# A change to a kernel

A Trainium2 kernel in Tile. Each change is traced through the code before it is run; then its result is given, and at the end why.

## The inputs

From the reference program:

~~~python
D_MODEL = 2048
BATCH = 1
SEQ = 512
DEPTH = 1
PLE_DIM = 256
A_HEADS = 16
A_KV_GROUPS = 4
A_REP = A_HEADS // A_KV_GROUPS
HEAD_DIM = 64
A_WIDTH = A_HEADS * HEAD_DIM
A_KV_WIDTH = A_KV_GROUPS * HEAD_DIM
CMP_LEN = 32
CMP_STRIDE = 16
CMP_RATIO = CMP_LEN // CMP_STRIDE
SEL_BLOCK = 64
SEL_TOP_N = 16
WINDOW = 512
Q_BLOCK = 128
FORCE_BONUS = 1000.0
B_WIDTH = D_MODEL // 2
B_GROUPS = 8
B_GROUP_DIM = B_WIDTH // B_GROUPS
B_CHUNK = 128
N_BRANCHES = 2
NEG = -1e30
EPS = 1e-6
IN_SPLITS = [A_WIDTH,
             6 * A_KV_WIDTH,
             3 * A_HEADS,
             A_WIDTH,
             2 * B_WIDTH,
             B_WIDTH,
             N_BRANCHES * D_MODEL]
IN_WIDTH = int(sum(IN_SPLITS))
SPLIT_IDX = [int(c) for c in np.cumsum(IN_SPLITS)[:-1]]
kernel_name = "hybrid_nsa_gmlp_gated_block"
_drawn_inputs = setup_inputs
def setup_inputs(seed: int = 0) -> dict:
    key = jax.random.key(seed)
    ks = jax.random.split(key, 24)
    f32 = jnp.float32
    nrm = lambda k, shape, sc: jax.random.normal(k, shape, f32) * sc
    L = DEPTH
    return {
        "x": nrm(ks[0], (BATCH, SEQ, D_MODEL), 1.0),
        "p": nrm(ks[1], (DEPTH, BATCH, SEQ, PLE_DIM), 1.0),
        "norm_g": 1.0 + nrm(ks[2], (L, D_MODEL), 0.05),
        "w_in": nrm(ks[3], (L, D_MODEL, IN_WIDTH), D_MODEL ** -0.5),
        "cmp_pe_k": nrm(ks[4], (L, CMP_LEN, HEAD_DIM), 0.1),
        "cmp_w1_k": nrm(ks[5], (L, CMP_LEN, HEAD_DIM, HEAD_DIM), (CMP_LEN * HEAD_DIM) ** -0.5),
        "cmp_w2_k": nrm(ks[6], (L, HEAD_DIM, HEAD_DIM), HEAD_DIM ** -0.5),
        "cmp_pe_v": nrm(ks[7], (L, CMP_LEN, HEAD_DIM), 0.1),
        "cmp_w1_v": nrm(ks[8], (L, CMP_LEN, HEAD_DIM, HEAD_DIM), (CMP_LEN * HEAD_DIM) ** -0.5),
        "cmp_w2_v": nrm(ks[9], (L, HEAD_DIM, HEAD_DIM), HEAD_DIM ** -0.5),
        "ln_v_g": 1.0 + nrm(ks[10], (L, B_WIDTH), 0.05),
        "ln_v_b": nrm(ks[11], (L, B_WIDTH), 0.02),
        "sgu_w": nrm(ks[12], (L, B_GROUPS, B_CHUNK, B_CHUNK), B_CHUNK ** -0.5),
        "sgu_b": 1.0 + nrm(ks[13], (L, B_GROUPS, B_CHUNK), 0.05),
        "w_up_a": nrm(ks[14], (L, A_WIDTH, D_MODEL), A_WIDTH ** -0.5),
        "w_up_b": nrm(ks[15], (L, B_WIDTH, D_MODEL), B_WIDTH ** -0.5),
        "w_out": nrm(ks[16], (L, D_MODEL, D_MODEL), D_MODEL ** -0.5),
        "w_ple": nrm(ks[17], (L, PLE_DIM, D_MODEL), PLE_DIM ** -0.5),
        "w_ple_gate": nrm(ks[18], (L, D_MODEL, D_MODEL), D_MODEL ** -0.5),
        "final_g": 1.0 + nrm(ks[19], (D_MODEL,), 0.05),
    }
def setup_inputs(seed=0):
    import zlib
    import numpy as np
    out = dict(_drawn_inputs(seed))
    spreads = {}
    factors = {'norm_g': 2.693,
     'cmp_pe_k': 8.0,
     'cmp_w1_k': 4.451,
     'cmp_w2_k': 4.421,
     'cmp_pe_v': 21.044,
     'ln_v_g': 8.0,
     'ln_v_b': 33.621,
     'sgu_b': 6.026}
    for name, (base, spread) in spreads.items():
        noise = np.random.default_rng([zlib.crc32(name.encode()), seed]).standard_normal(out[name].shape)
        drawn = base * np.exp(spread * noise) if base else spread * noise
        out[name] = __import__('jax').numpy.asarray(drawn.astype(out[name].dtype))
    for name, factor in factors.items():
        out[name] = (out[name] * factor).astype(out[name].dtype)
    return out
~~~

## The kernel

This version passes the check below. Parts that the changes do not touch are left out, as marked.

~~~python
import math
from collections import deque
from contextlib import ExitStack
from functools import partial
import numpy as np
import concourse.bass as bass
import concourse.tile as tile
from concourse import mybir
from concourse._compat import with_exitstack
from concourse.masks import make_identity
F32 = mybir.dt.float32
F32R = mybir.dt.float32r
# ... lines 13 to 19 left out
D = 2048
TT = S // P
KT = D // P
# ... lines 23 to 84 left out
def kernel_body(ctx: ExitStack, tc: tile.TileContext, x, p, norm_g, w_in,
# ... lines 86 to 95 left out
    stream = ctx.enter_context(tc.tile_pool(name="stream", bufs=3))
# ... lines 97 to 110 left out
    edge = ctx.enter_context(tc.tile_pool(name="edge", bufs=1, side="right"))
    steps = edge.tile([P, 56], F32, name="pad_r")
    ob_h = acts.tile([P, 8, S], F32R, name="ob_h")
    ob_l = acts.tile([P, 8, S], F32R, name="ob_l")
    actp = ctx.enter_context(tc.tile_pool(name="actp", bufs=1, side="right"))
# ... lines 116 to 141 left out
    def flush():
        todo = list(deferred)
        deferred.clear()
        for f in todo:
            f()
    def high(hi, src, scale=None):
        if scale is None:
            nc.scalar.copy(hi, src)
        else:
            nc.scalar.mul(hi, src, scale)
    def low(hi, lo, src, scale=None):
        if scale is None:
            nc.vector.tensor_tensor(out=lo, in0=src, in1=hi.bitcast(F32), op=ALU.subtract)
        else:
            nc.vector.scalar_tensor_tensor(out=lo, in0=src, scalar=scale, in1=hi.bitcast(F32),
                                           op0=ALU.mult, op1=ALU.subtract)
    def split(hi, lo, src, scale=None, later=False):
        high(hi, src, scale)
        if later:
# ... lines 161 to 164 left out
    background = deque()
    rings = {"raw": 3, "b11": 4, "b12": 4, "T": 9, "x": 9, "a": 9, "c": 9}
    ring_loads = {tag: [] for tag in rings}
    last_sub, before, spots = [], [], {}
# ... lines 169 to 192 left out
    def add_job(job):
# ... lines 194 to 197 left out
        if job.kind == "S":
            half, c2 = job.kt // 2, job.c2
            ld = {}
            if job.sums:
                for p, j in products(job):
                    c, k = {"1": (job.c0, 0), "2": (job.c0, half), "3": (c2, half)}.get(p, (0, 0))
# ... lines 204 to 208 left out
            if job.reload:
                first = [("b11", 0), ("b12", 0)] + [(t, j) for j in range(1, half // 2) for t in ("b12", "b11")]
                for tag, j in first + [(t, j) for t in ("b22", "b11'", "b21") for j in range(half // 2)]:
                    c, k = (job.c0, c2)[tag[2] == "2"], half * (tag[1] == "2") + 2 * j
# ... lines 213 to 219 left out
            groups = [[(tag, j) for j in range(half // 2) for tag in tags] for tags in
# ... lines 221 to 223 left out
            for group in groups:
                for tag, j in group:
                    c, k = (job.c0, c2)[tag[2] == "2"], half * (tag[1] == "2") + 2 * j
# ... lines 227 to 245 left out
    raw, parts = {}, {}
# ... lines 247 to 249 left out
    def load_to(i):
        while state["loads"] <= min(i, len(loads) - 1):
            tag, src, n, cols = loads[state["loads"]]
            if tag == "raw":
                t = stream.tile([P, n, cols], F32, tag="raw", name="raw")
# ... lines 255 to 267 left out
            if tag == "T":
                nc.gpsimd.dma_start(t, wide_weights(jobs[-1], "b11", 4 + state["T"]), accum_op=ALU.add)
# ... lines 270 to 319 left out
    def split_to(i, more=1, lows=True):
# ... lines 321 to 347 left out
        while state["low"] <= min(i, state["high"] - 1):
# ... lines 349 to 369 left out
            if job.wide is not None and k == "6":
                nc.gpsimd.dma_start(raw[ld["b12", n]], wide_weights(job, "b21", n), accum_op=ALU.add)
# ... lines 372 to 380 left out
    def slow_one():
        if slow:
            if state["step"] is not None:
                i = state["step"] = (state["step"] + 1) % 16
                nc.scalar.copy(steps[:, i:i + 1], eps_t)
                nc.gpsimd.tensor_copy(steps[:, 16 + i:17 + i], steps[:, i:i + 1])
            slow.popleft()()
    def pop():
# ... lines 389 to 393 left out
        while state["due"] >= 1:
            state["due"] -= 1
            if background:
                background.popleft()()
# ... lines 398 to 442 left out
    def gemm():
        si = 0
        for job in jobs:
# ... lines 446 to 448 left out
            if job.kind == "S":
                sets = {}
                quad["spare"] = {"o": "g", "g": "o", "s": "o", "t": "o"}[job.banks[0]]
                half = job.kt // 2
# ... lines 453 to 559 left out
    def run_behind():
        todo = list(lows_behind)
        lows_behind.clear()
# ... lines 563 to 577 left out
    def h_chunk(c, temps, homes):
# ... lines 579 to 612 left out
        return [partial(whole, "b", hi_t), partial(whole, "a", lo_t), s1, s2, s3, s4]
# ... lines 614 to 621 left out
    def final_kv(t, c, o, src):
        if o is None:
# ... lines 624 to 626 left out
            nc.scalar.copy(o, src)
        b = 0 if c else 1
        kv_rows[b, t] = o
        split(vt[:, b, t, :, 0:HD], vt[:, b, t, :, HD:], o[:, 256:].rearrange("p (g d) -> p g d", g=GROUPS), later=True)
        if t == 3 and not b or b and t == 1:
            later(partial(turn_k, b, t // 2))
        if t == 3:
            later(lambda: deferred.append(partial(turn_k, b, b)))
    def turn_k(b, hf):
        ps = bank("o", "ps_kt")
# ... lines 637 to 641 left out
        for a in range(2):
            for e in range(2):
                nc.scalar.copy(ob_h[rows[e], kk(b, 2 * a + e), sl], ps[rows[e], a * 256:a * 256 + 256])
        def lows():
# ... lines 646 to 650 left out
            if not b and not hf:
                deferred.append(partial(twin_keys, 0))
# ... lines 653 to 660 left out
    def evac_vcg(ps):
        for t in range(TT):
            nc.scalar.copy(vc_rows["t"][:, t], ps[t][:, :256])
        behind.append(lambda: evac_gates(ps))
    def evac_gates(ps):
        for t in range(TT):
            nc.scalar.activation(gates[:, t], ps[t][:, 256:304], AF.Tanh, scale=0.5)
        deferred.append(lambda: nc.vector.tensor_scalar(
            out=gates.rearrange("p t c -> p (t c)"), in0=gates.rearrange("p t c -> p (t c)"), scalar1=1.0, scalar2=0.5,
            op0=ALU.add, op1=ALU.mult))
    def turn_vc(a):
        ps = bank("s", "ps_vct")
# ... lines 673 to 675 left out
    qs, held = {}, []
    def evac_q(ft):
        def f(ps):
            pair = ring((0, 3, 2)[ft % 3], F32R)
            for hh in range(2):
# ... lines 681 to 686 left out
                (held if state["slot"] in ((2, 3), (4, 3)) else deferred).append(partial(low, q[a], q[b], ps[a], sc))
# ... lines 688 to 696 left out
    def evac_za(ft):
        def f(ps):
            halves = [slice(a, a + 256) for a in (256, 0) if (ft, a) in half_done]
            if halves:
                t = tmp_pool["p"].tile([P, S], F32, tag=tmp_pool["tag"], name="zt", bufs=tmp_pool["n"])
            else:
                t = o32[:, ft]
                half_done.update(((ft, 0), (ft, 256)))
            nc.scalar.activation(t, ps, AF.Tanh, scale=0.5)
            def gate():
                nc.vector.scalar_tensor_tensor(out=t, in0=t, scalar=1.0, in1=ps, op0=ALU.add, op1=ALU.mult)
                for sl in halves:
                    nc.gpsimd.tensor_tensor(out=o32[:, ft, sl], in0=o32[:, ft, sl], in1=t[:, sl], op=ALU.mult)
                if len(halves) == 1:
                    a = 256 - halves[0].start
                    nc.gpsimd.tensor_copy(o32[:, ft, a:a + 256], t[:, a:a + 256])
                    half_done.add((ft, a))
                if halves:
                    o32_complete(ft, len(halves))
            deferred.append(gate)
        return f
    xs, ys = ("g", "g", "s", "s"), ("t", "t", "o", "o")
    zs = "t", "t", "g", "g"
    tok = None
    def evac_c(which, a):
        def f(ps):
            th, tl = (tok[:, :, which, i] for i in range(2))
            src = ps.rearrange("p (n o e) -> p e o n", n=NCMP, o=8)
            halves = slice(0, 64), slice(64, 128)
            part = [(halves[e], halves[r], 2 * a + r, e) for r in range(2) for e in range(2)]
            for dst, srow, g, e in part:
                nc.scalar.copy(th[dst, :, g, :NCMP], src[srow, e])
            def rest(i):
                for dst, srow, g, e in part[2 * i:2 * i + 2]:
                    nc.vector.tensor_tensor(out=tl[dst, :, g, :NCMP], in0=src[srow, e],
                                            in1=th[dst, :, g, :NCMP].bitcast(F32), op=ALU.subtract)
                if not i:
                    lows_behind.append(partial(rest, 1))
            lows_behind.append(partial(rest, 0))
        return f
    pl_in, ple_t = {}, {}
    dram = ctx.enter_context(tc.tile_pool(name="dram", bufs=1, space=bass.MemoryType.DRAM))
    spill = dram.tile([S, D], F32, name="spill")
    o32_dram = dram.tile([P, 8, S], F32, name="o32_d")
    hsum_dram = {p: dram.tile([P, 8, S], F32R, name="hsum" + p) for p in "563"}
    oa_dram = dram.tile([P, 7, 2, 4, 256], F32R, name="oa_d")
    ob_dram = dram.tile([P, 7, 2, 4, 256], F32R, name="ob_d")
    up_sums = [{p: dram.tile([P, 4, 512], F32, name=f"t{p}{i}") for p in "5674"} for i in range(2)]
    h3_dram = dram.tile([P, 8, S], F32R, name="h3_d")
    out_sums = [{p: dram.tile([P, 8, 512], F32, name=f"o{p}{i}") for p in "5674"} for i in range(2)]
    gate_sums = dram.tile([P, 8, 2, 512], F32, name="g7")
    ws_dram = dram.tile([P, 8, P], F32, name="ws_d")
    def evac_ple(cg):
        def f(ps):
# ... lines 751 to 759 stand in the diff
    for cg in range(4):
        job = Job(f"pl{cg}", "N", w_ple, 512 * cg, 512, 2, lambda k: (pl_in["h"][:, k], pl_in["l"][:, k]),
                  evac_ple(cg), (xs, ys)[cg % 2])
        if cg == 0:
            job.per_load = 1
        add_job(job)
    def kc_job(a):
        add_job(Job(f"kc{a}", "T", w_in, C_KV + 128 * a, 128, KT, h_act, evac_c(0, a)))
    kc_job(0)
    add_job(Job("vcg", "N", w_in, ((slice(0, 256), C_KV + 256), (slice(256, 304), C_G)), 304, KT, h_act, evac_vcg,
                ("o", "o", "t", "t")))
    kc_job(1)
    def q_job(ft):
        add_job(Job(f"q{ft}", "T", w_in, C_Q + 128 * ft, 128, KT, h_act, evac_q(ft)))
    def z_job(ft):
        add_job(Job(f"za{ft}", "T", w_in, C_ZA + 128 * ft, 128, KT, h_act, evac_za(ft)))
    phase_b_units = 16 * 14
    u_dram, vn_dram, zb_dram = (dram.tile([S, 1024], F32, name=n) for n in ("u_d", "vn_d", "zb_d"))
    mix = {}
    def block(t, c):
        return slice(t * P, t * P + P), slice(c, c + 512)
    def later(f):
        deferred.append(lambda: deferred.append(f))
    def part_act(p, k, t):
        sl = slice(t * P, t * P + P)
        if p in "124":
            k, sl = k + 8 * (p != "1"), slice(t * P + 256 * (p == "4"), t * P + 256 * (p == "4") + P)
            return act_h(k, sl), act_l(k, sl)
        if p == "7":
            sl = slice(t * P + 256, t * P + 256 + P)
            return act_h(k, sl), act_l(k, sl)
        return sum_part(p, k, sl), sum_part(p, k, slice(t * P + 256, t * P + 256 + P))
    def kv_act(p, k, t):
        if p != "7":
            return part_act(p, k, t)
        return tuple(ob_h[:, k, t * P + o:t * P + o + P] for o in (0, 256))
    def evac_quad(final, place=None, tiles=True, then=None, negate=False):
        keep = {}
        def e(p, ps):
            if p in "156":
                tag, pool, bufs = {"1": ("s1", quad["pool"], 2), "5": ("hi", stream, 4), "6": ("lo", stream, 3)}[p]
                keep[p] = [pool.tile([P, 512], F32, tag=tag, name="keep" + p, bufs=bufs) for _ in range(2)]
                for t in range(2):
                    nc.scalar.copy(keep[p][t], ps[t])
                if then:
                    then(p, keep[p][1])
            elif p in "372":
                other, row, c = {"3": ("6", 0, 512), "7": ("5", 2, 512), "2": ("1", 0, 0)}[p]
                for t in range(2):
                    o = keep[other][t]
                    if place:
                        o = place(row + t, c)
                        if negate and c:
                            nc.vector.scalar_tensor_tensor(out=o, in0=ps[t], scalar=-1.0, in1=keep[other][t],
                                                           op0=ALU.mult, op1=ALU.subtract)
                        else:
                            nc.vector.tensor_tensor(out=o, in0=ps[t], in1=keep[other][t], op=ALU.add)
                        if final:
                            later(lambda o=o: final(o, o))
                        continue
                    if then and p == "7":
                        copy = quad["pool"].tile([P, 512], F32, tag="s1", name="copy7", bufs=2)
                        nc.scalar.copy(copy, ps[t])
                        def rest(o=o, t=t, copy=copy):
                            nc.vector.tensor_tensor(out=o, in0=copy, in1=o, op=ALU.add)
                            later(lambda: final(row + t, c, o, o))
                        deferred.append(rest)
                        continue
                    nc.vector.tensor_tensor(out=o, in0=ps[t], in1=o, op=ALU.add)
                    later(lambda o=o, t=t: final(row + t, c, o, o))
                if then:
                    then(p, keep[other][1])
            else:
                for t in range(2):
                    if place:
                        (final or nc.scalar.copy)(place(2 + t, 0), ps[t])
# ... lines 836 to 850 left out
    def final_u(t, c, o, src):
        nc.scalar.activation(o, src, AF.Gelu_apprx_tanh)
        later(lambda: nc.gpsimd.dma_start(u_dram[block(t, c)], o))
    def u_then(p, o):
        if p not in "12":
            return
        nc.scalar.copy(small[:, 73:74], eps_t)
# ... lines 858 to 867 left out
    def final_vn(t, c, o, src):
        nc.scalar.activation(o, src, AF.Gelu_apprx_tanh)
        def rest():
            nc.vector.bn_stats(bst[:, t, c // 512], o)
            nc.gpsimd.dma_start(vn_dram[block(t, c)], o)
        later(rest)
    def final_zb(t, c, o, src):
        g = mix["pool"].tile([P, 512], F32, tag="v", name="g", bufs=2)
        nc.scalar.activation(g, src, AF.Tanh, scale=0.5)
        def rest():
            nc.vector.scalar_tensor_tensor(out=o, in0=g, scalar=1.0, in1=src, op0=ALU.add, op1=ALU.mult)
            nc.gpsimd.dma_start(zb_dram[block(t, c)], o)
        deferred.append(rest)
# ... lines 881 to 886 left out
    gate_dram = [dram.tile([S, D], F32, name=f"gate{n}") for n in range(2)]
# ... lines 888 to 892 left out
    for q, (c, n) in enumerate(((0, 0), (0, 1), (1024, 0), (1024, 1))):
        add_job(Job(f"m{q}", "S", w_in, C_M + D * n + c, 512, KT, part_act, evac_quad(final_gate(n, c)),
# ... lines 895 to 908 left out
    def gate_a(cg, t):
        o = parts_of["h"][cg][:, t]
        nc.vector.scalar_tensor_tensor(out=o, in0=parts_of["l"][cg][:, t], scalar=1.0, in1=o,
                                       op0=ALU.add, op1=ALU.mult)
    def final_up(i):
        def f(t, c, o, src):
            g, m = (parts_of[n][2 * i + c // 512] for n in "lh")
            nc.vector.scalar_tensor_tensor(out=g[:, t], in0=g[:, t], scalar=1.0, in1=src, op0=ALU.add, op1=ALU.mult)
            if not c:
                f = lambda: add(m[:, t], m[:, t], g[:, t])
                for _ in range(i * (1 + t // 2)):
                    f = partial(deferred.append, f)
                deferred.append(f)
            elif t % 2:
                nc.gpsimd.dma_start(m[:, t - 1:t + 1], g[:, t - 1:t + 1], accum_op=ALU.add)
        return f
    for i in range(2):
        add_job(Job(f"ua{i}", "S", w_up_a, 1024 * i, 512, 8, slot_act(oa_slot), evac_quad(None, lambda t, c, i=i: place_up_a(t, 1024 * i + c), negate=True),
                    (("o", "t", "s"), ("g", "t", "s"))[i]))
    for i in range(2):
        add_job(Job(f"ub{i}", "S", w_up_b, 1024 * i, 512, 8, slot_act(ob_slot), evac_quad(final_up(i), tiles=False),
                    (("o", "t", "s"), ("g", "t", "s"))[i], sums=up_sums[i]))
    x_tiles = {}
    x2_dram = dram.tile([S, D], F32, name="x2_d")
    x2t_dram = dram.tile([P, 2, 4, S], F32R, name="x2t_d")
    s3x_dram = dram.tile([P, 2, 8, 256], F32R, name="s3x_d")
    def add_x(cg, t, src):
        o = x_tiles[cg][t]
        nc.vector.tensor_tensor(out=o, in0=o, in1=src, op=ALU.add if cg in (0, 3) else ALU.subtract)
    def evac_out(p, ps):
        added = {"1": 0, "2": 0, "7": 2, "4": 2, "6": 2}.get(p)
        negated = {"1": 0, "7": 2, "5": 2, "3": 0}.get(p)
        for t in range(2 if negated is not None else 0):
            o = stream.tile([P, 512], F32, tag="hi", name="term", bufs=4)
            nc.scalar.mul(o, ps[t], -1.0)
            nc.gpsimd.dma_start(x2_dram[block(negated + t, 512)], o, accum_op=ALU.add)
        for t in range(2 if added is not None else 0):
            add_x(0, added + t, ps[t])
        if p == "4":
            later(lambda: store_x2(0))
    add_job(Job("wo0", "S", w_out, 0, 512, KT, part_act, evac_out, ("t", "g", "s", "o"), order=LATE, bank_of=LATE_BANK,
                sums=out_sums[0]))
    add_job(Job("wo2", "S", w_out, 1536, 512, KT, part_act,
                evac_quad(lambda t, c, o, src: add_x(2 if c else 3, t, src), tiles=False), ("o", "t", "s"), c2=1024,
                sums=out_sums[1]))
    f_tiles, x2_tiles, sg_tiles = {}, {}, {}
    ss = small[:, 48:64].rearrange("p (t c) -> p t c", t=TT)
    def place(tag, dtype):
        return actp.tile([P, 4, S], dtype, tag=tag, name="p_" + tag)
    homes = {}
    def home(p, c):
        return homes[p, c].rearrange("p a s -> p (a s)").rearrange("p (h k s) -> p h k s", h=2, k=4)
    def gate_act(p, k, t):
        sl = slice(t * P, t * P + P)
        return tuple(home(p, k // 4)[:, i, k % 4, sl] for i in range(2))
    row_tiles = {}
    def wide_rows(name):
# ... lines 966 to 974 stand in the diff
            return wide_rows(n + q)[:, t]
        def tanh():
            for t in range(2):
                nc.scalar.activation(of("sg", t), of("sg", t), AF.Tanh, scale=-0.5 if half else 0.5)
        def squares(t):
# ... lines 980 to 989 stand in the diff
                tag, pool, n = ("s1", quad["pool"], 2) if p == "6" and cb else ("lo", stream, 3) if p == "6" else ("hi", stream, 4)
                o = keeps[p, cb, t] = pool.tile([P, 512], F32, tag=tag, name="keep" + p, bufs=n)
                nc.scalar.copy(o, ps[t])
            return
        if p in "137":
            q, other = {"1": "a2", "3": "b6", "7": "c5"}[p]
# ... lines 996 to 1002 stand in the diff
    def finish_last(t, cb, ps):
        cols = slice(512 * cb, 512 * cb + 512)
        x2, ple = (wide_rows(n)[:, t, cols] for n in ("xd", "pled"))
        sg = stream.tile([P, 512], F32, tag="hi", name="sg", bufs=4)
        nc.scalar.activation(sg, ps, AF.Tanh, scale=0.5)
        def add_on():
            ple_add(x2, ple, sg)
            nc.scalar.activation(sg, x2, AF.Square, scale=D ** -0.5, accum_out=ss[:, 2 + t, 2 * cb:2 * cb + 1])
        if cb:
            add_on()
        else:
            deferred.append(add_on)
    rest = small[:, 64:68]
    half_power = small[:, 76:78]
    nc.gpsimd.memset(half_power, -0.5)
    def mean_to(t, n):
        r = rest[:, t:t + n]
        nc.vector.tensor_reduce(out=r, in_=ss[:, t:t + n, 0:2], axis=AX.X, op=ALU.add)
        nc.vector.tensor_scalar(out=r, in0=r, scalar1=EPS, scalar2=None, op0=ALU.add)
    def root(o):
        nc.gpsimd.tensor_tensor(out=o, in0=o, in1=half_power[:, :o.shape[1]], op=ALU.pow)
    def put_row(t, half):
        o, r = wide_rows("x" + "ab"[half])[:, t], rest[:, t:t + 1]
        if half:
            nc.vector.scalar_tensor_tensor(out=o, in0=o, scalar=r, in1=f_tiles["fg"][:, 1024:], op0=ALU.mult, op1=ALU.mult)
        else:
            nc.scalar.mul(o, o, r)
        nc.sync.dma_start(out[t * P:t * P + P, 1024 * half:1024 * half + 1024], o)
    def weigh_rows(q, t, cols=slice(1024)):
        sl = wide_rows("x" + q)[:, t, cols]
        g = 1024 * quads[q][1]
        nc.vector.tensor_tensor(out=sl, in0=sl, in1=f_tiles["fg"][:, g:g + cols.stop], op=ALU.mult)
    def end_row(ps, t):
        row = 2 + t
        rs = rest[:, row:row + 1]
        mean_to(row, 1)
        finish_last(t, 1, ps)
        last, second = t == 1, slice(512, 1024)
        xc, xd = wide_rows("xc")[:, t], wide_rows("xd")[:, t]
        o = stream.tile([P, 512], F32, tag="lo", name="weighed", bufs=3) if last else xd[:, second]
        if last:
            nc.vector.tensor_tensor(out=o, in0=xd[:, second], in1=f_tiles["fg"][:, second], op=ALU.mult)
        nc.vector.tensor_tensor(out=rs, in0=rs, in1=ss[:, row, 2:3], op=ALU.add)
        root(rs)
        def place(c, n):
            return out[row * P:row * P + P, c:c + n]
        if last:
            nc.scalar.mul(xd[:, :512], xd[:, :512], rs)
            nc.scalar.dma_start(place(0, 512), xd[:, :512])
        def finish(o, c):
            if last:
                nc.vector.tensor_scalar(out=o, in0=o, scalar1=rs, scalar2=None, op0=ALU.mult)
            else:
                g = f_tiles["fg"][:, c:c + o.shape[1]]
                nc.vector.scalar_tensor_tensor(out=o, in0=o, scalar=rs, in1=g, op0=ALU.mult, op1=ALU.mult)
            nc.sync.dma_start(place(c, o.shape[1]), o)
        if last:
            finish(xc, 1024)
            finish(o, 512)
# ... lines 1062 to 1068 stand in the diff
    run = gemm()
    with tc.tile_pool(name="xin", bufs=4, side="right") as xin:
        xt = [xin.tile([P, D], F32, tag="xt", name=f"xt{t}") for t in range(TT)]
        pl_in["out"] = xin.tile([P, 4, TT, 512], F32, name="ple", bufs=1)
        p_nat = xin.tile([P, TT, 256], F32, name="p_nat", bufs=1)
        pl_in["h"], pl_in["l"] = ob_h[:, 0:2], ob_l[:, 0:2]
        sq = ob_h[:, 4:8].rearrange("p f t -> p (f t)")
        g_row = xin.tile([P, P], F32, name="g_row", bufs=1)
        nc.gpsimd.memset(g_row, 0.0)
        g_col = xin.tile([P, KT], F32, name="g_col", bufs=1)
        st = xin.tile([P, TT, 2], F32, name="st", bufs=1)
        order = xin.tile([P, 1], F32, name="order", bufs=1)
        nc.sync.dma_start(p_nat, p.rearrange("(t p) c -> p t c", p=P))
        nc.gpsimd.dma_start(g_row[:KT], norm_g.rearrange("(k p) -> k p", p=P))
        load_to(2)
        for t in range(TT):
            nc.sync.dma_start(xt[t], x[t * P:t * P + P])
            if t in (1, 2):
                load_to(2 + t)
        spin = bank("o", "ps_spin")
        def keep_busy(n):
            for _ in range(n):
                nc.tensor.matmul(spin[:, :P], ident, ident, start=True, stop=True)
        def stats(t):
            nc.scalar.activation(sq, xt[t], AF.Square, accum_out=st[:, t, 0:1])
            nc.scalar.activation(st[:, t, 1:2], st[:, t, 0:1], AF.Sqrt, bias=eps_t, scale=1.0 / D)
        def scale(t):
            nc.vector.reciprocal(st[:, t, 0:1], st[:, t, 1:2])
            nc.vector.tensor_scalar(out=xt[t], in0=xt[t], scalar1=st[:, t, 0:1], scalar2=None, op0=ALU.mult)
        banks = {}
        def turn(k):
            b = banks[k] = bank("ssggssttoossttoo"[k], "ps_x")
            for t in range(TT):
                nc.tensor.transpose(b[:, t * P:t * P + P], xt[t][:, k * P:k * P + P], ident)
        def turned(k):
            split(act_h(k), act_l(k), banks[k], g_col[:, k:k + 1])
        keep_busy(8)
        state["more"] = 0
        for j in range(2):
            b = bank("t", "ps_p")
            for t in range(TT):
                nc.tensor.transpose(b[:, t * P:t * P + P], p_nat[:, t, j * P:j * P + P], ident)
            if j == 0:
                for t in range(2):
                    nc.vector.tensor_copy(pl_in["h"][:, j, t * P:t * P + P], b[:, t * P:t * P + P])
                split_to(j, 0)
                nc.scalar.copy(pl_in["h"][:, j, 2 * P:], b[:, 2 * P:])
                low(pl_in["h"][:, j], pl_in["l"][:, j], b)
            else:
                split(pl_in["h"][:, j], pl_in["l"][:, j], b)
# ... lines 1119 to 1160 left out
    quad["ring"] = ph_r.enter_context(tc.tile_pool(name="ring", bufs=1))
    def weight_sum(job, q, p, first, second):
        ks = slice(2 * q, 2 * q + 2)
        o = job.sums[p][:, ks]
        def of(name):
            if name in job.sums:
                return job.sums[name][:, ks]
            return weights(job, ks.start + job.kt // 2 * (name[1] == "2"), 2, job.c2 if name[2] == "2" else job.c0)
        return [lambda: nc.gpsimd.dma_start(o, of(first)),
                lambda: nc.gpsimd.dma_start(o, of(second), accum_op=ALU.add)]
    slow.extend(lambda r=slice(t * P, t * P + P): nc.gpsimd.dma_start(x2_dram[r, 512:1024], x[r, 512:1024]) for t in range(TT))
    summed = [j for j in jobs if j.sums]
    for group in (summed[0:2], summed[2:3], summed[3:4]):
        for p, first, second in (("5", "b12", "b11"), ("7", "b22", "b12"), ("6", "7", "b11"), ("4", "6", "b21")):
            chains = [weight_sum(job, q, p, first, second) for job in group for q in range(job.kt // 4)]
            for step in range(2):
                slow.extend(c[step] for c in chains)
    gate_parts = [("b22", "b12", u) for u in range(8)]
    for n in range(2):
        slow.extend(lambda i=i, u=q[2], name=q[n], kw={"accum_op": ALU.add} if n else {}:
# ... lines 1181 to 1196 left out
    with tc.tile_pool(name="cmp", bufs=1) as cmp:
# ... lines 1198 to 1219 left out
        for c in range(4):
            background.extend(h_chunk(c, lambda: [o32[:, i].rearrange("p (a t) -> p a t", a=2) for i in range(4)],
                                      {"5": ob_h, "6": ob_l, "3": vt_flat}))
            if c == 1:
                background.extend(lambda n=n, c=c: split(*(w1t[i][n][:, :, c.start // 8 ^ n] for i in "hl"), w1r[n][:, c])
                                  for n in range(2) for c in (slice(0, 8), slice(8, 16)))
        background.append(lambda: [state.update(pops=0.5), background.extend(
            stores["3"] + stores["6"])])
        for _ in range(5):
            background.popleft()()
# ... lines 1230 to 1233 left out
        for n in range(2):
            src = b[:, n * NCMP:(n + 1) * NCMP].rearrange("p (s o e) -> p e o s", s=2, o=8)
            for e, rows in enumerate((slice(0, 64), slice(64, 128))):
                h, l = (tok[rows, :, n, i, 0, NCMP:] for i in range(2))
                high(h, src[rows, e])
                deferred.append(partial(low, h, l, src[rows, e]))
# ... lines 1240 to 1253 left out
        for n, (rows, other) in enumerate(sides):
            for m in range(8):
# ... lines 1256 to 1260 left out
                if m == 7:
                    nc.tensor.matmul(hid[n][:, :2 * width], wh, both, start=False, stop=True)
                    nc.scalar.copy(moved_b[rows], hid[n][other, :2 * width])
                    nc.scalar.copy(moved_a[rows], hid[n][rows, width:2 * width])
                if m % 4 == 3:
                    fill(1)
        quad["b12"].append(partial(ring, 2, F32))
# ... lines 1268 to 1279 left out
        nc.scalar.activation(t, y, AF.Tanh, scale=0.5)
        nc.vector.scalar_tensor_tensor(out=y, in0=t, scalar=1.0, in1=y, op0=ALU.add, op1=ALU.mult)
        for r in range(4):
            nc.vector.tensor_scalar(out=h[:, :, r], in0=y, scalar1=0.5, scalar2=None, op0=ALU.mult)
# ... lines 1284 to 1301 left out
    quad["pool"] = ph_x.enter_context(tc.tile_pool(name="quad0", bufs=1))
    load_next()
    finish("kv")
    assert not background
# ... lines 1306 to 1324 left out
    slots = []
# ... lines 1326 to 1329 left out
    def scores(s):
# ... lines 1331 to 1347 left out
        for hh, o in enumerate(outs):
            h = 2 * ft + hh
            pt = att.tile([P, S], F32, tag="prob", name="prob", bufs=6)
            for j in range(len(br)):
                nc.vector.tensor_tensor_reduce(
                    out=pt[:, j * n:j * n + n], in0=o[:, j], in1=b0[:, 512 - n:], scale=-SLOPE[h], scalar=3.0e38,
                    op0=ALU.add, op1=ALU.min, accum_out=st[:, 0, j, hh:hh + 1])
            pts.append(pt)
        def exps():
            for hh in range(2):
                for j in range(len(br)):
                    sl = pts[hh][:, j * n:j * n + n]
                    nc.scalar.activation(sl, sl, AF.Exp, bias=st[:, 0, j, hh:hh + 1], scale=-1.0,
                                         accum_out=st[:, 1, j, hh:hh + 1])
# ... lines 1362 to 1364 left out
    def weigh(s):
# ... lines 1366 to 1369 left out
        for hh in range(2):
            for j in range(nb):
                sl = pts[hh][:, j * n:j * n + n]
                gate = 16 * (1 + br[j]) + 2 * ft + hh
                nc.vector.tensor_scalar(out=sl, in0=sl, scalar1=st[:, 1, j, hh:hh + 1],
                                        scalar2=gates[:, i, gate:gate + 1], op0=ALU.mult, op1=ALU.mult)
# ... lines 1376 to 1386 left out
    def transpose_probs(s, bi):
# ... lines 1388 to 1399 left out
        split(hi[:, :w], lo[:, :w], b[:, :w], later=True)
# ... lines 1401 to 1417 left out
    def fold(ft, hf):
# ... lines 1419 to 1424 left out
        nc.scalar.copy(t[0:64], o[64:128, :, 0])
        nc.scalar.copy(t[64:128], o[0:64, :, 1])
        def add():
# ... lines 1428 to 1430 left out
            if gated:
                nc.gpsimd.tensor_tensor(out=dst, in0=dst, in1=tf, op=ALU.mult)
# ... lines 1433 to 1437 left out
    def cmp_scores(g, a):
# ... lines 1439 to 1445 left out
        nc.scalar.copy(t[halves[a], 0], b[halves[1 - a]])
        if a:
            nc.scalar.copy(t[halves[a], 1], b[halves[a]])
        deferred.append(partial(add, t[halves[a], 0], t[halves[a], 0], t[halves[a], 1] if a else b[halves[a]]))
# ... lines 1450 to 1457 left out
    def cmp_softmax(g):
# ... lines 1459 to 1463 left out
        nc.scalar.copy(c, b.rearrange("p (i r n) -> p i r n", i=TT, r=4))
# ... lines 1465 to 1475 left out
    def cmp_weigh(g):
# ... lines 1477 to 1479 left out
        nc.vector.tensor_tensor(out=st[:, 1], in0=st[:, 0], in1=gates[:, :, 4 * g:4 * g + 4], op=ALU.mult)
        nc.gpsimd.tensor_tensor(out=c, in0=c, in1=st[:, 1].unsqueeze(3).to_broadcast([P, TT, 4, NCMP]), op=ALU.mult)
        nc.gpsimd.tensor_tensor(out=c[:, 0], in0=c[:, 0], in1=cm.unsqueeze(1).to_broadcast([P, 4, NCMP]), op=ALU.mult)
    def cmp_transpose(g):
# ... lines 1484 to 1488 left out
        nc.scalar.copy(t, b)
# ... lines 1490 to 1494 left out
    def cmp_values(ft):
# ... lines 1496 to 1499 left out
        nc.scalar.copy(t, b)
# ... lines 1501 to 1508 left out
    for f, u in zip((partial(cmp_scores, a=0), partial(cmp_scores, a=1), cmp_softmax), (3, 1, 4)):
# ... lines 1510 to 1518 left out
    for s in range(n + 3):
# ... lines 1520 to 1556 left out
        for at, e in enumerate(events):
# ... lines 1558 to 1560 left out
            if e[0] not in off_pe:
# ... lines 1562 to 1564 left out
                lent.clear()
# ... lines 1566 to 1568 left out
        if s % 6 == 5:
            for f in held:
                f()
            held.clear()
# ... lines 1573 to 1576 left out
    quad["pool"] = ph_q.enter_context(tc.tile_pool(name="quad", bufs=1))
# ... lines 1578 to 1597 left out
    def put_steps(w, c, dst, scale, negated=False):
        def put(n, tags, places, sl=slice(0, 512)):
            def f():
# ... lines 1601 to 1607 left out
                def rest():
# ... lines 1609 to 1612 left out
                deferred.append(rest)
# ... lines 1614 to 1618 left out
        def sums_24():
            f1, f2 = w["1"], w["2"]
            for o, x in ((f1, f2[:, hi_t]), (f2, f2[:, lo_t])):
                if negated:
                    nc.vector.scalar_tensor_tensor(out=o[:, lo_t], in0=x, scalar=-1.0, in1=f1[:, lo_t],
                                                   op0=ALU.mult, op1=ALU.subtract)
# ... lines 1625 to 1627 left out
    def oa_chunk(c):
# ... lines 1629 to 1634 left out
        return ([load] + 5 * [nothing] + [put("2", ("g0", "g1"), (5, 6))] + 3 * [nothing]
                + [put("1", ("g0",), (0,), lo_t), sums_13, sums_24, put("1", ("g1",), (2, 4)), nothing, put("2", ("g0",), (3, 1))])
    def nothing():
# ... lines 1638 to 1640 left out
    def merged_sums():
# ... lines 1642 to 1644 left out
        def parts(hi, lo, src, scale=None):
            high(hi, src, scale)
            deferred.append(lambda: low(hi, lo, src, scale))
        def whole(k, b, scale):
# ... lines 1649 to 1651 left out
            nc.scalar.mul(wholes[c][:, :, k % 2], b.rearrange("p (h t) -> p h t", h=2), scale)
        def first(k, b, scale):
            o = wholes[(k - 8) // 2][:, 1, k % 2]
            deferred.append(lambda: nc.vector.scalar_tensor_tensor(out=o, in0=b[:, hi_t], scalar=scale, in1=o,
                                                                   op0=ALU.mult, op1=ALU.subtract))
# ... lines 1657 to 1670 left out
        def parts_of_sum(p, at, scale=None):
# ... lines 1672 to 1676 left out
        for c in range(4):
            for f, piece in ((second, 9 + c),
                             (parts_of_sum("6", 3, -1.0), 10 + c), (parts_of_sum("5", 2), 14 + c), (fourth, 18 + c),
                             (parts_of_sum("3", 2), 20 + c)):
                plan[piece].append(partial(f, c))
# ... lines 1682 to 1705 left out
    for hf in range(2):
# ... lines 1707 to 1709 left out
        nc.vector.tensor_tensor(out=ws[hf], in0=b.rearrange("p (g t) -> p g t", g=4),
                                in1=tri.unsqueeze(1).to_broadcast([P, 4, P]), op=ALU.mult)
        nc.gpsimd.dma_start(ws_dram[:, 4 * hf:4 * hf + 4], ws[hf])
        fill(4)
    for c in range(4):
        background.extend(oa_chunk(c))
# ... lines 1716 to 1719 left out
    assert not background
    finish("zb")
    assert not background
    def aggregate():
# ... lines 1724 to 1727 left out
        nc.vector.scalar_tensor_tensor(out=shift, in0=mv[:, :, 0], scalar=-1.0, in1=sd, op0=ALU.mult, op1=ALU.mult)
    def group(g, both):
# ... lines 1730 to 1742 left out
        def second():
            grab("z", zb_dram, "g1", 1)
            w["h"] = mix["pool"].tile([P, TT, P], F32R, tag="v", name="mix_h", bufs=2)
            nc.scalar.copy(w["h"], w["v"])
# ... lines 1747 to 1751 left out
        def affine():
            w["p"] = stream.tile([P, 2, P], F32R, tag="hi", name="mix_p", bufs=4)
            nc.scalar.copy(w["p"][:, 0], w["w"])
            for i, op in enumerate((ALU.mult, ALU.add)):
                nc.vector.tensor_tensor(out=w["v"], in0=w["v"], in1=w["n"][:, i].unsqueeze(1).to_broadcast([P, TT, P]), op=op)
            nc.vector.tensor_tensor(out=w["p"][:, 1], in0=w["w"], in1=w["p"][:, 0].bitcast(F32), op=ALU.subtract)
        def spatial():
# ... lines 1759 to 1761 left out
            def gate():
                u, z = (w[n].rearrange("p t c -> p (t c)") for n in "uz")
                nc.vector.scalar_tensor_tensor(out=u, in0=b, scalar=sgu_bt[:, g:g + 1], in1=u, op0=ALU.add, op1=ALU.mult)
                nc.vector.tensor_tensor(out=u, in0=u, in1=z, op=ALU.mult)
            deferred.append(gate)
        def turn():
# ... lines 1768 to 1770 left out
            def keep():
# ... lines 1772 to 1775 left out
                nc.scalar.mul(o, b, 0.5)
            deferred.append(keep)
        return [first, slow_one, nothing, slow_one, normal, nothing if g < 4 else slow_one, affine, second,
                slow_one, nothing, spatial, slow_one, nothing, turn]
    def group_pair(c):
# ... lines 1781 to 1785 left out
        return (group(c, both) + group(c + 4, both) + [nothing, put("2", ("g0", "g1"), (5, 6)), nothing, nothing,
                put("1", ("v",), (0,), lo_t), sums_13, sums_put, nothing, put("2", ("g1",), (3, 1)), nothing])
    background.append(aggregate)
    for c in range(4):
        background.extend(group_pair(c))
# ... lines 1791 to 1799 left out
    load_oa, load_ob = partial(load_slot, oa_slot, oa_dram), partial(load_slot, ob_slot, ob_dram)
# ... lines 1801 to 1808 left out
    assert not background and not slow
# ... lines 1810 to 1819 left out
    def gates_a(cgs):
        background.extend(lambda cg=cg, t=t: gate_a(cg, t) for cg in cgs for t in range(TT))
# ... lines 1822 to 1834 left out
    assert not background
# ... lines 1836 to 1843 left out
    def turn_merged(i, banks, fills, each):
        fills = list(fills)
        for cg in (2 * i + 1, 2 * i):
# ... lines 1847 to 1849 left out
            for j in (0, 2):
# ... lines 1851 to 1864 left out
                for e, b in enumerate(pair):
                    begin = len(deferred)
                    split(act_h(k + e, sl), act_l(k + e, sl), b[:, sl], scale, later=True)
                    begin = begin if e else len(deferred)
                    each(k + e, b, scale)
                    if i and cg % 2:
                        again = deferred[begin:]
                        deferred[begin:] = [partial(deferred.extend, again)]
                fill(fills.pop(0))
    finish("ub0")
    assert not background
# ... lines 1876 to 1880 left out
    background.extend(sevens)
# ... lines 1882 to 1892 left out
    def turn_x2(cg, banks, units, each=None):
        for j in (0, 2):
# ... lines 1895 to 1901 left out
            for i, b in enumerate(pair):
                nc.scalar.copy(w[:, i], b)
# ... lines 1904 to 1933 left out
    def sum_6(c):
        a = whole[0, c]
        o = a[:, :, hi_t]
        nc.vector.scalar_tensor_tensor(out=o, in0=o, scalar=-1.0, in1=a[:, :, lo_t], op0=ALU.mult, op1=ALU.subtract)
        parts_at("6", c, o)
    def sum_3(c):
        o = whole[0, c][:, :, hi_t]
        nc.vector.scalar_tensor_tensor(out=o, in0=o, scalar=-1.0, in1=whole[1, c][:, :, lo_t], op0=ALU.mult, op1=ALU.subtract)
        parts_at("3", c, o)
    def tasks(f, *cs):
        background.extend(partial(f, c) for c in cs)
    load_x(0, new_x())
    background.extend(plan)
# ... lines 1947 to 1949 left out
    assert not background
# ... lines 1951 to 1971 left out
    assert not background
# ... lines 1973 to 1976 left out
    def load_rows(q, tag, t):
        top, half = quads[q]
        row_tiles[tag + q] = t
        for i in range(2):
            r, c = slice((2 * top + i) * P, (2 * top + i) * P + P), slice(1024 * half, 1024 * half + 1024)
            nc.gpsimd.dma_start(wide_rows(tag + q)[:, i], (x2_dram if tag == "x" else spill)[r, c])
    def last_quarter():
        store_x2(3)
        def each(j, pair):
            for i, b in enumerate(pair):
                for p, t in (("2", lo_t), ("4", hi_t)):
                    v = home(p, 1)
                    split(v[:, 0, j + i], v[:, 1, j + i], b[:, t], later=True)
        turn_x2(3, "os", (4, 4), each)
    def tail_parts(pair):
        pg.tails.extend((ob_h[:, 2 * j:2 * j + 2], ring(j, F32R)) for j in pair)
        ld = subs[-1][3]
        background.extend(lambda j=j: parts_later(*pg.tails[j], raw[ld["b12", 2 * j + 1]]) for j in pair)
    def open_spot(tag, *tiles):
        for t in tiles:
            spots.setdefault(tag, deque()).extend(t[:, i:i + 2] for i in range(0, t.shape[1], 2))
        load_next()
    def at_unit(n):
        if n == 0:
            open_spot("x", new_x())
        if n == 2:
            homes["2", 1], homes["4", 1] = place("h1", F32R), place("l1", F32R)
            homes["5", 1], homes["6", 1] = place("h2", F32R), place("l2", F32R)
            homes["3", 1], homes["7", 1] = place("h3", F32R), place("l3", F32R)
            last_quarter()
            return 2
        if n == 5:
            open_spot("x", new_s4(1, F32))
            for f in (third_sum, sum_5, sum_6, sum_3):
                tasks(f, 2, 3)
            homes["7", 0] = ob_l[:, 0:4]
            for i in range(2):
                nc.gpsimd.dma_start(home("7", 0)[:, i], s3x_dram[:, i, 0:4])
        if n == 8:
            open_spot("T", place("h0", F32))
        if n == 11:
            load_rows("a", "x", new_x())
            open_spot("T", new_s4(1, F32))
        if n == 14:
            assert not background
            open_spot("a", *(ring(i, F32) for i in range(4)))
            row_tiles["sga"] = place("h1", F32)
        if n == 16:
            load_rows("a", "ple", place("l0", F32))
        if n == 24:
            fg = f_tiles["fg"] = place("h1", F32).rearrange("p a s -> p (a s)")
            nc.gpsimd.dma_start(fg, bass.AP(tensor=final_g.tensor, offset=final_g.offset, ap=[[0, P], [1, D]]))
        if n == 26:
            row_tiles["sgb"] = place("h2", F32)
        if n in (28, 30):
            weigh_rows("a", n // 2 % 2)
        if n == 31:
            load_rows("b", "ple", place("l0", F32))
        if n in (32, 35, 41, 44):
            tail_parts(((n - 30) // 4,))
        if n in (32, 34):
            open_spot("c", ring(2 + n // 34, F32))
        if n == 36:
            load_rows("b", "x", new_s4(0, F32))
        if n == 38:
            open_spot("c", ob_h[:, 4:8].bitcast(F32))
        if n == 41:
            load_rows("c", "x", place("h3", F32))
        if n == 43:
            load_rows("c", "ple", place("l2", F32))
# ... lines 2047 to 2066 stand in the diff
    ph_r.close()
_INS = ["x", "p", "norm_g", "w_in", "cmp_pe_k", "cmp_w1_k", "cmp_w2_k", "cmp_pe_v", "cmp_w1_v", "cmp_w2_v",
        "ln_v_g", "ln_v_b", "sgu_w", "sgu_b", "w_up_a", "w_up_b", "w_out", "w_ple", "w_ple_gate", "final_g"]
_OUTS = [((1, 512, 2048), "float32")]
def kernel(**inputs):
    import concourse.bacc as _bacc
    from concourse.bass_utils import run_bass_kernel_spmd as _run
    nc = _bacc.Bacc("TRN2", target_bir_lowering=False, num_devices=1)
    arrays, args = {}, []
    for name in _INS:
        a = np.ascontiguousarray(inputs[name])
        arrays[f"in_{name}_dram"] = a
        args.append(nc.dram_tensor(f"in_{name}_dram", a.shape, mybir.dt.from_np(a.dtype), kind="ExternalInput").ap())
    for i, (shape, dtype) in enumerate(_OUTS):
        dt = mybir.dt.from_np(np.dtype(dtype))
        args.append(nc.dram_tensor(f"out_{i}_dram", shape, dt, kind="ExternalOutput").ap())
    with tile.TileContext(nc) as tc:
        kernel_body(tc, *args)
    r = _run(nc, [arrays], core_ids=[0])
    return r.results[0]["out_0_dram"]
~~~

## The check

Each version is built for the chip and then run in the instruction-level simulator with its race detector on. The run must end, and the outputs must be finite and agree with the reference within bounds. A version can fail by a data race, a semaphore race, a deadlock, NaN or inf, wrong values, a read of memory that it has not written, or a refusal by the build. The simulator fills memory that was never written with NaN and refuses most reads of bytes that still belong to an earlier tile. Tile gives a tile its slot at its first write; tiles of one tag take their slots in the order in which the code first writes them, while other ready work may be reordered; a deadlock over slots is found when the kernel is built. The race detector takes semaphore waits and drains, with what follows from them, as order. Queue order serves between TensorE's matmuls and transposes, except in the row-tile case below; on another engine it does not order a compute instruction's write after an earlier compute instruction's read, whatever the distance. It also counts as data races, when nothing orders them, two engines on one PSUM bank and 32-partition quadrant, reads included; two matmuls from different row tiles of one tiling mode into one bank and quadrant; and two Pool instructions in which different Q7 cores both read or both write the same 16 partitions, the cores being counted from each operand's start partition. A wait on an engine's compute instruction covers its earlier compute instructions. Most reads of SBUF or PSUM bytes last written under another tensor's name are refused, padding included.

## Change 1, to the kernel above

~~~diff
--- before.py
+++ after.py
@@ -751,9 +751,9 @@
             o = pl_in["out"][:, cg]
             for t in ((0, 1, 2, 3), (2, 3, 0, 1))[cg % 4 == 2]:
                 if "dddd dddd aaaa adad".split()[cg][t] == "a":
-                    nc.scalar.copy(o[:, t], ps[t])
+                    nc.scalar.mul(o[:, t], ps[t], 0.5)
                 else:
-                    nc.vector.tensor_copy(o[:, t], ps[t])
+                    nc.vector.tensor_scalar(out=o[:, t], in0=ps[t], scalar1=0.5, scalar2=None, op0=ALU.mult)
         return f
     def spilled(cg):
         return spill[:, 512 * cg:512 * cg + 512].rearrange("(t p) c -> p t c", p=P)
@@ -966,9 +966,9 @@
         return row_tiles[name].rearrange("p a s -> p (a s)").rearrange("p (t c) -> p t c", t=2)
     def ple_add(x2, ple, sg):
         nc.vector.scalar_tensor_tensor(out=sg, in0=sg, scalar=1.0, in1=ple, op0=ALU.add, op1=ALU.mult)
-        nc.vector.scalar_tensor_tensor(out=x2, in0=sg, scalar=0.5, in1=x2, op0=ALU.mult, op1=ALU.add)
+        nc.vector.tensor_tensor(out=x2, in0=sg, in1=x2, op=ALU.add)
     quads = {"a": (0, 0), "b": (0, 1), "c": (1, 1), "d": (1, 0)}
-    keeps = {}
+    keeps, squares = {}, []
     def finish_rows(q):
         top, half = quads[q]
         def of(n, t):
@@ -980,10 +980,14 @@
             nc.scalar.activation(of("sg", t), of("x", t), AF.Square, scale=D ** -0.5, accum_out=ss[:, 2 * top + t, half:half + 1])
         def times(t):
             nc.vector.scalar_tensor_tensor(out=of("sg", t), in0=of("sg", t), scalar=1.0, in1=of("ple", t), op0=ALU.add, op1=ALU.mult)
+            if q != "a":
+                nc.gpsimd.dma_start(of("x", t), of("sg", t), accum_op=ALU.add)
         def add_on(t):
-            nc.vector.scalar_tensor_tensor(out=of("x", t), in0=of("sg", t), scalar=0.5, in1=of("x", t), op0=ALU.mult, op1=ALU.add)
-            later(lambda: squares(t))
-        return [tanh] + [partial(f, t) for t in range(2) for f in (times, add_on)]
+            nc.vector.tensor_tensor(out=of("x", t), in0=of("sg", t), in1=of("x", t), op=ALU.add)
+            later(partial(squares, t))
+        if q == "a":
+            return [nothing] * 4 + [tanh] + [partial(f, t) for t in range(2) for f in (times, add_on)]
+        return [tanh] + [partial(f, t) for f in (times, squares) for t in range(2)]
     def evac_wide(p, ps, cb):
         if p in "256":
             for t in range(2):
@@ -996,7 +1000,9 @@
             for t in range(2):
                 nc.vector.tensor_tensor(out=wide_rows("sg" + q)[:, t, 512 * cb:512 * cb + 512], in0=ps[t], in1=keeps[other, cb, t], op=ALU.add)
             if cb:
-                background.extend([nothing] * (4 * (q == "a")) + finish_rows(q))
+                steps = finish_rows(q)
+                background.extend(steps if q == "a" else steps[:3])
+                squares.extend(steps[3:])
             return
         for t in range(2):
             finish_last(t, 0, ps[t])
@@ -1062,7 +1068,6 @@
         else:
             for o, c in ((xd[:, :512], 0), (xc, 1024), (o, 512)):
                 background.append(partial(finish, o, c))
-            background.extend(partial(put_row, t, 1) for t in range(2))
     pg = Job("pg", "S", w_ple_gate, 0, 512, KT, gate_act, evac_wide, (("o", "s"), ("t", "g")), order=WIDE, bank_of=WIDE_BANK, wide=gate_sums)
     pg.tail, pg.tails = end_row, []
     add_job(pg)
@@ -2047,20 +2052,24 @@
         if n == 45:
             load_rows("d", "x", place("l0", F32))
             row_tiles["sgc"] = place("h2", F32)
-        if n == 47:
+        if n == 46:
+            background.extend(squares)
+            squares.clear()
+        if n == 48:
             mean_to(0, 2)
-        if n == 48:
             root(rest[:, 0:2])
             load_rows("d", "ple", place("l3", F32))
-        if n in (49, 51):
-            put_row(n // 51, 0)
+        if n in (49, 50):
+            put_row(n % 2, 0)
+        if n == 51:
+            put_row(0, 1)
         return 1
     n = 0
     while n < 52:
         step = at_unit(n)
         fill(4 if step == 1 else 0)
         n += step
-    background.extend(partial(weigh_rows, q, 1, slice(n)) for q, n in (("d", 512), ("c", 1024)))
+    background.extend([partial(weigh_rows, "d", 1, slice(512)), partial(put_row, 1, 1), nothing, nothing, *squares, partial(weigh_rows, "c", 1)])
     finish("pg")
     probe(nc, [bank(b, "ps_z") for b in "ot"], ob_h, f_tiles["fg"], ident)
     ph_q.close()
~~~

### Trace

1. The hunks in order.
 - evac_ple: the copies of `ps[t]` into `pl_in["out"][:, cg]` gain a factor 0.5, on ScalarE and VectorE.
 - ple_add: the `scalar=0.5` form becomes a plain add of `sg` and `x2`. `keeps, squares = {}, []` makes a new list in the kernel body.
 - finish_rows: for q other than "a", an accumulating DMA from GpSimd adds `sg` into `x`; the step lists differ by q.
 - evac_wide: the steps are divided between `background` and `squares`.
 - end_row: two `put_row(t, 1)` calls leave the background.
 - at_unit: `squares` is drained at n == 46, `mean_to(0, 2)` moves from 47 to 48, and `put_row` moves to 49, 50 and 51.
 - Tail: `weigh_rows("d", 1, ...)`, `put_row(1, 1)`, two `nothing`, `*squares`, `weigh_rows("c", 1)`.

2. The factor. The old sum was x + 0.5·(tanh+1)·ple; the new one is x + (tanh+1)·(0.5·ple). Do all users lose their 0.5? ple_add, add_on and the accumulating DMA all add without a scale, and the ple rows come from `spill` through load_rows. The printed uses agree. The VectorE form reads one PSUM tensor and writes fp32 to SBUF, and `nc.scalar.mul(..., 0.5)` is equally legal. How `pl_in["out"]` reaches `spill` stands in left-out lines.

3. Two things named `squares`. finish_rows holds `def squares(t)`, which is local there, so `partial(squares, t)` takes the function. evac_wide and at_unit never assign the name, so they take the outer list, and `.extend` and `.clear` are legal on it. No name error arises.

4. The accumulating DMA. `nc.gpsimd.dma_start(of("x", t), of("sg", t), accum_op=ALU.add)` is issued from GpSimd, the only side that may accumulate by the DMA page of the Trainium skill. That page also warns that another access to the bytes must wait for the DMA's semaphore. Tile makes the semaphores from the tile accesses: squares(t) reads `of("x", t)` later in code order and gets a wait, as does any weigh_rows on it. squares also overwrites `sg`, which the DMA reads, and that is a tracked write after read. No loose access shows here.

5. Lists by hand, for q = "b" or "c": finish_rows returns `[tanh] + [partial(f, t) for f in (times, squares) for t in range(2)]`, that is tanh, times0, times1, squares0, squares1. `steps[:3]` goes to the background and `steps[3:]` is squares0, squares1. That split is consistent.

6. Lists by hand, for q = "a": it returns four `nothing`, then tanh, times0, add_on0, times1, add_on1, nine entries. `background.extend(steps if q == "a" else steps[:3])` queues all nine. The next line, `squares.extend(steps[3:])`, has no condition on q. For "a" it stores entries 3 to 8: nothing, tanh, times0, add_on0, times1, add_on1. Are these removed before use? The only printed removal is `squares.clear()` at n == 46, after `background.extend(squares)`. So the whole arithmetic of quadrant a is queued a second time.

7. Is the "a" branch really reached? `{"1": "a2", ...}[p]` gives q = "a" for p "1", and the old code's `4 * (q == "a")` stood under the same `if cb`. The units around it fit: `load_rows("a", "x", ...)` at n == 11, `row_tiles["sga"]` at 14, ple at 16, `weigh_rows("a", ...)` at 28 and 30. The first run lies before 28. The second is taken from the background from n == 46 on.

8. What the second run touches. `of` resolves through `wide_rows(n + q)`, so to `row_tiles["sga"]`, `row_tiles["plea"]` and `row_tiles["xa"]`. Nothing printed rebinds these keys: later loads use "pleb", "xb", "sgb" and so on. `sga` is `place("h1", F32)`, and `place` takes `actp.tile(..., tag=tag)` from a pool with bufs=1. At n == 24, `fg = f_tiles["fg"] = place("h1", F32)` asks for the same single slot and is first written by a GpSimd DMA there.

9. Can that slot be handed over? Tile releases a tile after all its accessors, and the accessors of `sga` now include the second tanh, times and add_on. Could these be reordered early, since they are ready? The second tanh and times need only `sga` and `plea`, so perhaps. The second add_on0 cannot: it does `nc.vector.tensor_tensor(out=of("x", t), in0=of("sg", t), in1=of("x", t), op=ALU.add)`, and `xa` was rewritten earlier in code order by `weigh_rows("a", 0)` at n == 28 or 30, whichever takes that row. That instruction reads `f_tiles["fg"]`. So: the fg load waits for the slot h1; h1 waits for the release of `sga`; the release waits for the second add_on; that add waits for weigh_rows; weigh_rows waits for the fg load. The cycle closes and no reordering breaks it.

10. The same pattern at l0: `plea` is `place("l0")` from n == 16, and "pleb" takes l0 at n == 31, while the second times reads `plea` after n == 46. Alone this might be resolved by reordering, but it adds nothing needed for the cycle above.

11. Remaining places, briefly. `mean_to(0, 2)` at 48 reads `ss[:, 0:2, 0:2]`, whose b column is written by squares0 and squares1 of b, queued behind the six stray entries. Whether enough background entries run by 48 depends on `state["pops"]` in left-out lines. `put_row(0, 1)` at 51 and `put_row(1, 1)` in the tail both follow `root` in code order. The `*squares` in the tail is unpacked where the list is built, so c's squares run only if c's evacuation came before it, which the left-out lines decide.

12. Weighing. Were the build to go through, the second run would add quadrant a's term to rows already weighed by fg, giving wrong values. The slot cycle comes before that: it rests on printed tags, one buffer, and true data dependences, so it holds on every schedule. The low-priority doubts about squares and mean_to come later. The forecast is a deadlock over slot h1, found while the kernel is built.

Verdict before the run: it deadlocks (chance of passing: 4 in 100).

### Result

The version deadlocked.

~~~text
DeadlockException: Deadlock detected!
Tile raw_13273 (needed by I-13274, InstDMACopy from kernel.py::265) is waiting for a slot of tag 'raw' (without tag= or offset=, a tile's tag is its name) of pool 'stream' (bufs=3); all of that tag's slots are held by raw_12943, raw_12945, raw_12947.
Tile p_h1_13138 (needed by I-13139, InstDMACopy from kernel.py::2033) is waiting for a slot of tag 'h1' of pool 'actp' (bufs=1); all of that tag's slots are held by p_h1_12949.
If the tiles on a line above must be live at the same time, raise bufs= for their tag or give some of them another tag.
  line 2092, in kernel: with tile.TileContext(nc) as tc:
~~~

## Trying a fix

Steps 6 and 9 found it: the unconditional `squares.extend(steps[3:])` queues quadrant a's work twice. `p_h1_13138`, the fg load, waits for `p_h1_12949`, which is `sga`; the `raw_13273` line likely follows from that. Only quadrants b and c should put steps in `squares`.

~~~diff
--- before.py
+++ after.py
@@ -1003,5 +1003,5 @@
                 steps = finish_rows(q)
                 background.extend(steps if q == "a" else steps[:3])
-                squares.extend(steps[3:])
+                squares.extend([] if q == "a" else steps[3:])
             return
         for t in range(2):
~~~

Quadrant a now runs once, so `sga` has no accessor after `weigh_rows` and h1 can pass to fg. At n == 46 only the squares steps of b, and of c if already evacuated, are queued. The remaining risk is the order hidden until now: b's squares must be popped before `mean_to(0, 2)` at 48, and c's must be stored before the tail list is built. Both rest on left-out counts, but six fewer entries help the first. Chance of passing: 84 in 100.

The patched version passed the check.

The run confirms that with quadrant a kept out of `squares` the build completes and the outputs agree, and that the squares of b and c come in time; it does not show which order the left-out counts give, and the patched version was not run on a chip. The patch cures the fault and gives up no part of the change. That `p_h1_12949` "is `sga`" is likely, not shown by the message.

## Why change 1 failed

Deciding rule, from the check's account of slots and the code: the one slot of a tag passes on after every access to its tile, so no later access to that tile may depend on the tag's next tile.

Before the change, `background.extend([nothing] * (4 * (q == "a")) + finish_rows(q))` queued each step once, and quadrant a's steps came before the `weigh_rows` calls that read `fg`.

On a chip. The build stops while the instructions are being ordered, so no program exists and nothing reaches a chip.

The trace in hindsight. Step 6 decided it by running the lists, and step 9 closed the cycle over slot h1; the message reports the fg load's wait for that slot. One phrase is false: step 12 says the second run "would add quadrant a's term". By then `squares(t)` has put the squares of x into `sga`, so the second tanh would act on those and another value would be added (not run).

Step 11's doubt about `mean_to(0, 2)` is not settled by the failure. The patched version has `mean_to` at 48 too, without the six entries ahead of b's two squares, and its `*squares` in the tail is unchanged; it passed. That part of step 11, and the handling of `pl_in["out"]` in step 2, rested on left-out lines. Step 10's l0 question is not named by the message, and the patched version lacks the second read of `plea`.

To carry over. When a list of deferred steps is divided between two queues by a condition, expand both sides for each case and check that no step lands in both; a repeated step extends its tiles' lives and can close a cycle over a tag with one slot.
